# A change to a kernel

A Trainium2 kernel in raw Bass. Each change is traced through the code before it is run; then its result is given, and at the end why.

## The inputs

From the reference program:

~~~python
D_MODEL = 1024
BATCH = 1
SEQ = 512
DEPTH = 2
ATT_WIDTH = D_MODEL // 2
ATT_DIM = 64
ATT_HEADS = ATT_WIDTH // ATT_DIM
ATT_KV_HEADS = 2
KV_WIDTH = ATT_KV_HEADS * ATT_DIM
ROPE_DIM = ATT_DIM // 4
ROPE_THETA = 500000.0
CMP_BLOCK = 32
CMP_STRIDE = 16
SEL_BLOCK = 64
SEL_TOPK = 16
WINDOW = 512
Q_BLOCK = 128
FORCE_BONUS = 1.0e4
M_WIDTH = D_MODEL - ATT_WIDTH
M_HEADS = 4
M_DIM = M_WIDTH // M_HEADS
M_CHUNK = 64
M_CONV = 4
D_FF = ((8 * D_MODEL // 3 + 127) // 128) * 128
FFN_CONV = 3
RMS_EPS = 1e-6
IN_SIZES = (ATT_WIDTH, KV_WIDTH, KV_WIDTH, KV_WIDTH, KV_WIDTH, KV_WIDTH, KV_WIDTH,
            3 * ATT_HEADS, 2 * M_WIDTH, M_WIDTH, 2 * M_HEADS, M_WIDTH)
IN_COLS = sum(IN_SIZES)
kernel_name = 'hybrid_nsa_mlstm_convffn_adaln'
_drawn_inputs = setup_inputs
def setup_inputs(seed: int = 0) -> dict:
    key = jax.random.key(seed)
    ks = jax.random.split(key, 24)
    n = jax.random.normal
    L_ = DEPTH
    x = n(ks[0], (BATCH, SEQ, D_MODEL), jnp.float32)
    c = n(ks[1], (BATCH, D_MODEL), jnp.float32)
    offset = jax.random.randint(ks[2], (BATCH, 1), 0, 4096, dtype=jnp.int32)
    positions = offset + jnp.arange(SEQ, dtype=jnp.int32)[None, :]
    f_bias = jnp.linspace(3.0, 6.0, M_HEADS, dtype=jnp.float32)[None, :] + 0.1 * n(ks[3], (L_, M_HEADS))
    i_bias = 0.1 * n(ks[4], (L_, M_HEADS))
    return {
        'x': x,
        'c': c,
        'positions': positions,
        'norm1_g': 1.0 + 0.05 * n(ks[5], (L_, D_MODEL)),
        'norm2_g': 1.0 + 0.05 * n(ks[6], (L_, D_MODEL)),
        'ada_w': n(ks[7], (L_, D_MODEL, 6 * D_MODEL)) * (0.5 * D_MODEL ** -0.5),
        'ada_b': 0.02 * n(ks[8], (L_, 6 * D_MODEL)),
        'w_in': n(ks[9], (L_, D_MODEL, IN_COLS)) * D_MODEL ** -0.5,
        'cmp_pos': 0.1 * n(ks[10], (L_, 2, CMP_BLOCK, ATT_DIM)),
        'cmp_w1': n(ks[11], (L_, 2, CMP_BLOCK * ATT_DIM, ATT_DIM)) * (CMP_BLOCK * ATT_DIM) ** -0.5,
        'cmp_w2': n(ks[12], (L_, 2, ATT_DIM, ATT_DIM)) * ATT_DIM ** -0.5,
        'att_norm_g': 1.0 + 0.05 * n(ks[13], (L_, ATT_WIDTH)),
        'm_conv_w': n(ks[14], (L_, M_CONV, 2 * M_WIDTH)) * M_CONV ** -0.5,
        'm_conv_b': 0.02 * n(ks[15], (L_, 2 * M_WIDTH)),
        'm_gate_b': jnp.concatenate([i_bias, f_bias], axis=-1),
        'm_norm_g': 1.0 + 0.05 * n(ks[16], (L_, M_WIDTH)),
        'w_out': n(ks[17], (L_, D_MODEL, D_MODEL)) * D_MODEL ** -0.5,
        'ffn_up': n(ks[18], (L_, D_MODEL, 2 * D_FF)) * D_MODEL ** -0.5,
        'ffn_conv_w': n(ks[19], (L_, FFN_CONV, D_FF)) * FFN_CONV ** -0.5,
        'ffn_conv_b': 0.02 * n(ks[20], (L_, D_FF)),
        'ffn_down': n(ks[21], (L_, D_FF, D_MODEL)) * D_FF ** -0.5,
        'final_g': 1.0 + 0.05 * n(ks[22], (D_MODEL,)),
    }
def setup_inputs(seed=0):
    import zlib
    import numpy as np
    out = dict(_drawn_inputs(seed))
    spreads = {}
    factors = {'norm2_g': 2.8, 'att_norm_g': 3.295, 'm_conv_b': 8.0, 'm_norm_g': 3.756, 'ffn_conv_b': 8.0}
    for name, (base, spread) in spreads.items():
        noise = np.random.default_rng([zlib.crc32(name.encode()), seed]).standard_normal(out[name].shape)
        drawn = base * np.exp(spread * noise) if base else spread * noise
        out[name] = __import__('jax').numpy.asarray(drawn.astype(out[name].dtype))
    for name, factor in factors.items():
        out[name] = (out[name] * factor).astype(out[name].dtype)
    return out
~~~

## The kernel

This version passes the check below. Parts that the changes do not touch are left out, as marked.

~~~python
from contextlib import ExitStack
import numpy as np
import concourse.bass as bass
from concourse import mybir
dt = mybir.dt
F32, F32R, BF16 = dt.float32, dt.float32r, dt.bfloat16
ALU = mybir.AluOpType
ACT = mybir.ActivationFunctionType
AX = mybir.AxisListType
P = 128
D = 1024
T = 512
# ... lines 13 to 17 left out
NH, DH, NG = 8, 64, 2
R = NH // NG
MH, MD = 4, 128
# ... lines 21 to 31 left out
PARS = [("ada_b", 48), ("norm1_g", KD), ("norm2_g", KD), ("m_conv_w", 4 * KD), ("cmp_pos", CB),
        ("ffn_conv_b", KF), ("m_conv_b", KD), ("ffn_conv_w", 3 * KF), ("att_norm_g", KD // 2),
        ("m_norm_g", KD // 2)]
AB, N1, N2, MW, CP, FB, MB, FW, MG = (sum(n for _, n in PARS[:i]) for i in range(9))
NPAR = sum(n for _, n in PARS)
U_QKV, U_MV, U_MO, U_MQK, U_OUT, U_UP, U_DOWN, UNITS = 0, 6, 8, 10, 14, 18, 40, 52
SLOT = 2048
RAW, HI = 3, 2
AUNITS = 24
ARING = 4
EARLY = 8
DOWN_K = [(0, 8), (8, 15), (15, 22)]
# ... lines 44 to 49 stand in the diff
T_BANK = (4, 5, 7, 6)
NW = NH * TT
BH = 2
NB = NH // BH
BW = BH * TT
W_OFF = [0, 512, 896, 1152]
W_ALL = 1280
NEXT_AT = {20: 0, 21: 1, 22: 2, 23: 3, 24: 4, 26: 5, 28: 6, 30: 7}
def slot_of(u):
    return (u + (u >= U_DOWN)) % RAW
def slot_need(u):
    before = [v for v in range(u) if slot_of(v) == slot_of(u)]
    return before[-1] + 1 if before else max(v for v in range(UNITS) if slot_of(v) == slot_of(u)) - UNITS + 1
def build(nc, x, c, positions, norm1_g, norm2_g, ada_w, ada_b, w_in, cmp_pos, cmp_w1, cmp_w2,
          att_norm_g, m_conv_w, m_conv_b, m_gate_b, m_norm_g, w_out, ffn_up, ffn_conv_w,
          ffn_conv_b, ffn_down, final_g, out):
    ctx = ExitStack()
    with ctx:
        cursor = [16512]
        def place(name, shape, dtype=F32, at=None):
            size = int(np.prod(shape[1:])) * (2 if dtype == BF16 else 4)
            if at is None:
                at = cursor[0]
# ... lines 73 to 79 stand in the diff
        h_lo = place("h_lo", [P, KD, T], F32R)
        raw_at = cursor[0]
        w_raw = place("w_raw", [P, RAW, SLOT])
        w_lo = place("w_lo", [P, RAW, SLOT], F32R, at=raw_at)
        w_hi = place("w_hi", [P, HI, SLOT], F32R)
        sq = place("sq", [P, T])
        diag = place("diag", [P, TT, P], at=cursor[0] - 4 * T)
        hm_at = cursor[0]
        hm = place("hm", [P, 3, T])
# ... lines 89 to 95 stand in the diff
        ones = place("ones", [P, P])
        eps = place("eps", [P, 1])
        ms = place("ms", [P, TT])
        root = place("root", [P, TT])
        tiny = place("tiny", [P, 1])
        par_all = place("par_all", [P, 4, P])
        par = place("par", [P, NPAR])
        cact = place("cact", [P, KD])
        mod = place("mod", [P, 48])
        am = place("am", [P, 2, KD])
        cos = place("cos", [P, TT, 2, HALF])
        sin = place("sin", [P, TT, 2, HALF])
        cmask = place("cmask", [P, TT, NCP])
        gate_b = place("gate_b", [MH, L, 2])
        ada_at = cursor[0]
        a_raw = place("a_raw", [P, 2, SLOT])
        union = cursor[0]
        hid_hi = place("hid_hi", [P, KF, T], F32R)
        hid_lo = place("hid_lo", [P, KF, T], F32R)
        end = cursor[0]
# ... lines 116 to 118 left out
            def place(self, name, shape, dtype=F32):
                size = (int(np.prod(shape[1:])) * 4 + 31) // 32 * 32
                t = place(name, shape, dtype, at=self.at)
                self.at += size
                assert self.at <= self.stop, (name, self.at - self.stop)
                return t
        mix = Region(union, end)
        tok_at = mix.at
        tok = mix.place("tok", [P, NJ, TT, P])
        qk = place("qk", [P, NJ, T], F32R, at=tok_at)
        mw = place("mw", [P, 3, T], at=tok_at)
        mws = place("mws", [P, 2, W_ALL], at=tok_at + 3 * T * 4)
        v_sw = mix.place("v_sw", [P, TT, 2, NG, DH + 1])
        v_m = mix.place("v_m", [P, TT, MH, MD + 1])
        mixt_at = mix.at
        mixt = mix.place("mixt", [P, TT, D])
        a_mix = place("a_mix", [P, 2, SLOT], at=mixt_at)
        a_slot = [a_raw[:, 0, :], a_raw[:, 1, :], a_mix[:, 0, :], a_mix[:, 1, :]]
        mqk_at = mix.at
# ... lines 138 to 144 stand in the diff
        pT = place("pT", [P, TT, 2, P], at=late)
        gif = mix.place("gif", [P, TT, NGATE + 2 * MH])
        asum0 = place("asum0", [P, 2, T], at=mixt_at - 8256)
        a_mqk = place("a_mqk", [P, 2, SLOT], at=mqk_at)
        a_tok = place("a_tok", [P, 2, SLOT], at=tok_at + 16384)
        a_early = a_slot + [a[:, i, :] for a in (a_mqk, a_tok) for i in range(2)]
        xtok = place("xtok", [P, TT, D], at=tok_at)
        otok = place("otok", [P, TT, D], at=mixt_at)
        prow = place("prow", [P, 4, P], at=late)
        pos_i = place("pos_i", [P, TT], dt.int32, at=late + 4096)
        ang = place("ang", [P, TT, HALF], at=late + 4096 + 64)
        angn = place("angn", [P, TT, HALF], at=late + 4096 + 64 + 128)
        posf = place("posf", [P, TT], at=late + 4096 + 64 + 256)
        invf = place("invf", [P, HALF], at=late + 4096 + 64 + 288)
        over = place("over", [P, TT, HALF], at=late + 4096 + 64 + 320)
# ... lines 160 to 166 stand in the diff
        csc = place("csc", [P, TT, NH, NCP], at=hm_at)
        hidk = att.place("hidk", [DH, NG, NCP])
        hidv = att.place("hidv", [DH, NG, 4, NCP])
        kcmp = att.place("kcmp", [P, NG, NCP])
        vcmp = att.place("vcmp", [P, NG, R, DH])
        w2 = att.place("w2", [DH, 2, DH])
        cmx = att.place("cmx", [P, TT, NH])
        csum = att.place("csum", [P, TT, NH])
        nmx = att.place("nmx", [P, NB, TT, BH, 2])
        coef = att.place("coef", [P, 2, TT])
        acol = att.place("acol", [P, 2, TT, MH])
# ... lines 178 to 181 left out
        ffn = Region(ada_at, union)
        fy = ffn.place("fy", [P, 2, T])
        ft = ffn.place("ft", [P, 2, T])
        psum = ctx.enter_context(nc.psum_tensor("psum", [P, 8, T], F32))
# ... lines 186 to 217 left out
        s_qm0, s_qm = sem("s_qm0"), sem("s_qm")
# ... lines 219 to 261 left out
        for i, tile in enumerate(tiles):
            row = 0
            for name, src in tile:
                loads.append((i, row, src))
                where[name] = i * P + row
                row += src.shape[0]
            assert row <= P
            tile_rows.append(row)
# ... lines 270 to 373 left out
        def _(pool):
            g = nc.gpsimd
            g.memset(ident[:], 0.0)
# ... lines 377 to 379 left out
            g.memset(ones[:], 1.0)
# ... lines 381 to 383 left out
            for m in (ident, identb):
# ... lines 385 to 394 left out
            def low(l, u, i=0):
                pool.wait_ge(s_hi, l * UNITS + i * BODY + (u + 1))
                g.tensor_tensor(w_lo[:, slot_of(u), :], w_raw[:, slot_of(u), :],
                                w_hi[:, u % HI, :].bitcast(F32), ALU.subtract).then_inc(s_lo, 1)
            def low_part(l, u, n):
                pool.wait_ge(s_hi, l * UNITS + u + 1)
                g.tensor_tensor(w_lo[:, slot_of(u), 0:n], w_raw[:, slot_of(u), 0:n],
                                w_hi[:, u % HI, 0:n].bitcast(F32), ALU.subtract).then_inc(s_lo, 1)
            def square(first, norm, c8):
                pool.wait_ge(s_xu, first + c8 + 1)
                if c8 == 0:
                    pool.wait_ge(s_ss, norm)
                    g.tensor_tensor(hm[:, 2, :], xT[:, 0, :], xT[:, 0, :], ALU.mult)
                else:
                    g.tensor_tensor(sq[:], xT[:, c8, :], xT[:, c8, :], ALU.mult)
# ... lines 410 to 414 left out
                    pool.drain()
            for c8 in range(KD - 2):
                square(0, 0, c8)
            with pool.Fori(0, L) as l:
                low(l, 0)
                pool.wait_ge(s_ss, 2 * l + 1)
                low(l, 1)
                g.memset(v_sw[:, :, :, :, DH:DH + 1], 1.0)
                g.memset(v_m[:, :, :, MD:MD + 1], 1.0)
                pool.drain().then_inc(s_vone, 1)
                for u in range(2, 16):
# ... lines 426 to 433 stand in the diff
                    else:
                        low(l, u)
                for h in range(NH):
                    pool.wait_ge(s_gated, l * NH + h + 1)
                    o3 = mixt[:, :, h * DH:(h + 1) * DH]
                    for br in range(2):
                        g.tensor_tensor(o3, o3, t12[:, h % 2, br], ALU.add)
                        if br == 0:
                            pool.drain()
                    pool.drain()
                    if h >= 1:
                        pool.wait_ge(s_asq, l * NH + h)
                    g.tensor_tensor(sqb[:], o3, o3, ALU.mult).then_inc(s_comb, 1)
# ... lines 447 to 453 left out
                def hidden_low(l, f, i, idx):
                    pool.wait_ge(s_fhi, l * KF + i * BODY + (f + 1))
                    g.tensor_tensor(hid_lo[:, bass.ds(idx, 1), :], ft[:, f % 2:f % 2 + 1, :],
                                    hid_hi[:, bass.ds(idx, 1), :].bitcast(F32), ALU.subtract)\
# ... lines 458 to 478 left out
        def _(act):
            s = nc.scalar
            act.dma_start(pos_i[:], positions[0].rearrange("(t p) -> p t", p=P),
                          allow_slow_non_contiguous=True).then_inc(s_pos, 16)
            for i, row, src in sorted(loads, key=lambda x: -x[0]):
                act.dma_start(prow[row:row + src.shape[0], i, :], src).then_inc(s_par, 16)
            def rope_tables():
                act.wait_ge(s_ang, 1)
                for i in range(2):
                    s.activation(sin[:, :, i, :], ang[:], ACT.Sin)
                act.wait_ge(s_ang, 2)
                for i in range(2):
# ... lines 491 to 497 stand in the diff
                    if late is not None and i == 0:
                        act.wait_ge(s_ag, late)
                    if i == 0:
                        act.wait_ge(s_ss, norm)
                    s.activation(hm[:, i, :], xT[:, KD - 2 + i, :], ACT.Square).then_inc(s_sql, 1)
                s.activation(tiny[:], eps[:], ACT.Sqrt)
            def high(l, u, i=0, n=SLOT):
                r = slot_of(u)
                before = sum(slot_of(v) == r for v in range(u))
                per = sum(slot_of(v) == r for v in range(UNITS))
                act.wait_ge(s_w[r], l * (32 * per) + i * (32 * BODY // RAW) + 32 * (before + 1))
                act.wait_ge(s_used, l * UNITS + i * BODY + (u - 1 + CREDIT))
                s.activation(w_hi[:, u % HI, 0:n], w_raw[:, r, 0:n], ACT.Copy).then_inc(s_hi, 1)
# ... lines 511 to 529 left out
            for c8 in range(KD):
                act.wait_ge(s_xT, c8 + 1)
                s.activation(xT[:, c8, :], bank[c8 % 6], ACT.Copy).then_inc(s_xu, 1)
            last_squares(0, 0)
            with act.Fori(0, L) as l:
# ... lines 535 to 544 left out
                def high_of(j, scale):
                    act.wait_ge(s_tp, l * NJ + (j - J_K + 4 if j >= J_K else j + 8) + 1)
                    b = T_BANK[(j - J_K + 4 if j >= J_K else j + 8) % 4]
                    s.activation(qk[:, j, :], bank[b], ACT.Copy, scale=scale).then_inc(s_thi, 1)
# ... lines 549 to 553 left out
                for u in range(U_OUT):
# ... lines 555 to 561 left out
                    if u == U_MV + 1:
                        for t in range(TT):
                            projected(act, l, 3, t)
                            s.activation(v_m[:, t, :, 0:MD], bank[t].rearrange("p (h d) -> p h d", h=MH), ACT.Copy)\
                                .then_inc(s_mvev, 1)
                    if u == U_MQK + 3:
                        act.wait_ge(s_col, l + 1)
                        cols = bank[6][:, 0:2 * TT * MH].rearrange("p (i t h) -> p i t h", i=2, t=TT)
                        s.activation(acol[:, 0], cols[:, 0], ACT.Copy)
                        s.activation(acol[:, 1], cols[:, 1], ACT.Exp, scale=-1.0).then_inc(s_acol, 1)
                    if u < U_OUT - 1:
                        high(l, u + 2, n=width(u + 2))
                    if u == 1:
                        for t in range(TT):
                            projected(act, l, 0, t)
                            s.activation(tok[:, 0:NH, t, :].rearrange("p h (s d) -> p h s d", s=2),
                                         bank[t].rearrange("p (h s d) -> p h s d", h=NH, s=1)
                                         .broadcast_to([P, NH, 2, DH]), ACT.Copy).then_inc(s_qev, 1)
# ... lines 580 to 586 stand in the diff
                            if c8 >= MH:
                                s.activation(craw[c8 - MH], bank[c8 % 4], ACT.Copy).then_inc(s_craw, 1)
                    if u == U_MQK:
                        act.wait_ge(s_hid, l + 1)
                        hid_ps = bank[4][0:DH, 0:4 * NCP].rearrange("p (i g n) -> p i g n", i=2, g=NG)
                        s.activation(hidk[:, :, 0:NC], hid_ps[:, 0, :, 0:NC], ACT.Silu)
                        for gr in range(NG):
                            last = s.activation(hidv[:, gr, :, 0:NC],
                                                hid_ps[:, 1, gr:gr + 1, 0:NC].broadcast_to([DH, 4, NC]), ACT.Silu)
                        last.then_inc(s_hids, 1)
                    if u == U_MQK + 1:
                        for c8 in (0, 1):
                            conv_silu(c8)
                        act.wait_ge(s_ib, l + 1)
                        s.activation(fe[:], fe[:], ACT.Exp, scale=-1.0)
                        act.drain()
                        s.activation(fe[:], fe[:], ACT.Ln, bias=ones[0:MH, 0:1]).then_inc(s_ln, 1)
                        for t in range(TT):
                            act.wait_ge(s_csub, l * TT + t + 1)
# ... lines 606 to 611 stand in the diff
                def evacuate(h):
                    act.wait_ge(s_PV, l * NW + TT * h + TT)
                    if h:
                        act.wait_ge(s_oT, l * NH + h)
                    s.activation(ot[:], psum[0:DH + 1, 4:6, :], ACT.Copy).then_inc(s_oev, 1)
                for z in range(NW):
                    if z % TT == 1 and z > TT:
                        evacuate(z // TT - 1)
                    if z % BW == BW - 1 and z < NW - 1:
                        max_rows(z // BW + 1)
                    if z == 2:
# ... lines 623 to 633 left out
                def mixer_high(c8):
                    act.wait_ge(s_mT, l * KD + c8 + 1)
                    s.activation(h_hi[:, c8, :], bank[c8 % 4], ACT.Copy,
# ... lines 637 to 671 left out
                def hidden_step(l, f, i, idx):
# ... lines 673 to 680 left out
                    s.activation(hid_hi[:, bass.ds(idx, 1), :], ft[:, f % 2:f % 2 + 1, :], ACT.Copy)\
# ... lines 682 to 693 left out
            for c8 in range(KD):
                act.wait_ge(s_yT, c8 + 1)
                s.activation(otok[:, :, c8 * P:(c8 + 1) * P],
                             bank[c8 % 4].rearrange("p (t n) -> p t n", t=TT), ACT.Copy).then_inc(s_yev, 1)
        @block.vector
        def _(dve):
# ... lines 700 to 709 left out
            v.tensor_tensor(ang[:], posf[:].unsqueeze(2).broadcast_to([P, TT, HALF]),
                            invf[:].unsqueeze(1).broadcast_to([P, TT, HALF]), ALU.mult)
            dve.drain()
            MAGIC = 12582912.0
            v.tensor_scalar(angn[:], ang[:], float(1 / (2 * np.pi)), MAGIC, ALU.mult, ALU.add)
            dve.drain()
            v.tensor_scalar(angn[:], angn[:], MAGIC, None, ALU.subtract)
            for step in (C1, C2, C3):
                dve.drain()
                v.scalar_tensor_tensor(out=ang[:], in0=angn[:], scalar=-step, in1=ang[:], op0=ALU.mult, op1=ALU.add)
# ... lines 720 to 723 left out
            v.tensor_scalar(over[:], angn[:], PI, -float(2 * np.pi), ALU.is_gt, ALU.mult)
# ... lines 725 to 733 left out
            def rstd(n):
# ... lines 735 to 740 left out
                v.tensor_tensor(diag[:], ident[:].unsqueeze(1).broadcast_to([P, TT, P]),
                                ms[:].unsqueeze(2).broadcast_to([P, TT, P]), ALU.mult).then_inc(s_dg, 1)
                dve.wait_ge(s_rb, n + 1)
            def norm(l, n, chunks, which):
                rstd(n)
                shift = (0, 24)[which]
                for c8 in range(KD + 1):
                    if c8 < KD:
                        if c8 >= 3:
                            dve.wait_ge(s_hlo, chunks + c8 - 2)
                        v.scalar_tensor_tensor(out=hm[:, c8 % 3, :], in0=xT[:, c8, :],
                                               scalar=am[:, which, c8:c8 + 1], in1=bank[7],
                                               op0=ALU.mult, op1=ALU.mult).then_inc(s_hm, 1)
                    if c8 >= 1:
                        b = c8 - 1
                        dve.wait_ge(s_hhi, chunks + b + 1)
                        v.scalar_tensor_tensor(out=h_lo[:, b, :], in0=hm[:, b % 3, :],
                                               scalar=mod[:, shift + b:shift + b + 1],
                                               in1=h_hi[:, b, :].bitcast(F32),
                                               op0=ALU.add, op1=ALU.subtract).then_inc(s_hlo, 1)
            def x_update(l, gate, ada=None):
                for q in range(4):
# ... lines 763 to 766 left out
                    for e in range(2):
                        c8 = 2 * q + e
                        ps = (pair((q + 2) % 3) if gate == 16 else pair((q + 1) % 3))[e]
                        v.scalar_tensor_tensor(out=xT[:, c8, :], in0=ps, scalar=mod[:, gate + c8:gate + c8 + 1],
                                               in1=xT[:, c8, :], op0=ALU.mult, op1=ALU.add).then_inc(s_xu, 1)
            def multiply(j, src, sums):
                cols, dst = src.rearrange("p (k n) -> p k n", k=KD // 2), sums[:, j // 2 % 2, :]
                for kk in range(KD // 2):
                    k = j % 2 * (KD // 2) + kk
                    if k == 0:
                        last = v.tensor_scalar(dst, cols[:, kk, :], cact[:, k:k + 1], None, ALU.mult)
                    else:
                        last = v.scalar_tensor_tensor(out=dst, in0=cols[:, kk, :], scalar=cact[:, k:k + 1], in1=dst,
                                                      op0=ALU.mult, op1=ALU.add)
# ... lines 781 to 803 left out
            with dve.Fori(0, L) as l:
# ... lines 805 to 813 left out
                v.scalar_tensor_tensor(out=am[:, 0, :], in0=mod[:, 8:16], scalar=1.0, in1=par[:, N1:N1 + KD],
                                       op0=ALU.add, op1=ALU.mult)
                dve.drain().then_inc(s_mod, 1)
                norm(l, 2 * l, 2 * KD * l, 0)
                def doubled(j, t, src):
                    return v.tensor_copy(tok[:, j:j + NG, t, :].rearrange("p g (s d) -> p g s d", s=2),
                                         src.rearrange("p (g s d) -> p g s d", g=NG, s=1)
                                         .broadcast_to([P, NG, 2, DH]))
                for j in range(EARLY, 16):
                    ada(l, j)
                for i in range(TT, 3 * TT):
# ... lines 825 to 829 left out
                    ps = bank[i % PB]
                    if group == 1:
                        doubled(J_X, t, ps[:, 0:128])
                        doubled(J_X + 2, t, ps[:, 128:256])
                        doubled(J_K, t, ps[:, 256:384])
                        last = v.tensor_copy(v_sw[:, t, 0, :, 0:DH],
                                             ps[:, 384:512].rearrange("p (g d) -> p g d", g=NG))
                    else:
                        doubled(J_K + 2, t, ps[:, 0:128])
                        v.tensor_copy(v_sw[:, t, 1, :, 0:DH], ps[:, 128:256].rearrange("p (g d) -> p g d", g=NG))
                        last = v.tensor_copy(gif[:, t, :], ps[:, 256:288])
# ... lines 841 to 846 left out
                cosb, sinb = (m[:].rearrange("p t s d -> p (t s) d").unsqueeze(1)
                              .broadcast_to([P, 14, 2 * TT, HALF]) for m in (cos, sin))
                v.tensor_tensor(rt[:, 0], x1, sinb, ALU.mult)
                v.tensor_tensor(rt[:, 1], x2, sinb, ALU.mult)
                dve.drain()
                v.tensor_tensor(x1, x1, cosb, ALU.mult)
                v.tensor_tensor(x2, x2, cosb, ALU.mult)
                dve.drain()
                v.tensor_tensor(x1, x1, rt[:, 1], ALU.subtract)
                v.tensor_tensor(x2, x2, rt[:, 0], ALU.add)
                dve.drain().then_inc(s_rope, 1)
                for j in range(18, AUNITS):
                    ada(l, j)
# ... lines 860 to 865 stand in the diff
                v.scalar_tensor_tensor(out=am[:, 1, :], in0=mod[:, 32:40], scalar=1.0, in1=par[:, N2:N2 + KD],
                                       op0=ALU.add, op1=ALU.mult)
                dve.drain().then_inc(s_mod, 1)
                dve.wait_ge(s_ift, l + 1)
                v.tensor_scalar(ib[:], bank[5][0:MH, :], gate_b[:, bass.ds(l, 1), 0:1].rearrange("h a b -> h (a b)"),
                                None, ALU.add)
                v.tensor_scalar(fb[:], bank[7][0:MH, :], gate_b[:, bass.ds(l, 1), 1:2].rearrange("h a b -> h (a b)"),
                                None, ALU.add)
                dve.drain()
                v.scalar_tensor_tensor(out=fe[:], in0=fb[:], scalar=-1.0, in1=fb[:], op0=ALU.mult, op1=ALU.max)
                dve.drain().then_inc(s_ib, 1)
                for n in range(4):
                    dve.wait_ge(s_tp, l * NJ + n + 1)
                    for half in range(2):
                        p0, p1 = half * DH, (half + 1) * DH
                        src = bank[T_BANK[n]][p0:p1, :].rearrange("p (n c s) -> p n c s", s=2, c=CS // 2)
                        for ab in range(2):
                            col = CP + n // 2 * CS + ab * (CS // 2)
                            last = v.tensor_tensor(
                                xab[p0:p1, n, ab, :].rearrange("p (n c) -> p n c", c=CS // 2), src[:, :, :, half],
                                par[p0:p1, col:col + CS // 2].unsqueeze(1).broadcast_to([DH, NCP, CS // 2]),
                                ALU.add)
                    last.then_inc(s_tev, 1)
                for n in range(4):
                    dve.wait_ge(s_thi, l * (NJ - 4) + n + 1)
# ... lines 891 to 897 stand in the diff
                    low = qk[DH:P, h, :]
                    v.scalar_tensor_tensor(out=low, in0=bank[T_BANK[h % 4]][DH:P, :], scalar=DH ** -0.5,
                                           in1=low.bitcast(F32), op0=ALU.mult, op1=ALU.subtract).then_inc(s_tev, 1)
                def conv_rest(c0):
                    for k in (2, 1, 0):
                        sh = MC - 1 - k
                        for c8 in (c0, c0 + 1):
                            if k == 2 and c0 >= MH:
                                dve.wait_ge(s_craw, l * MH + c8 - MH + 1)
                            elif k == 2:
                                dve.wait_ge(s_cv1, l * 2 * MH + c8 + 1)
                            last = v.scalar_tensor_tensor(
                                out=mqk[:, c8, sh:T], in0=(bank[c8 % 4] if c0 < MH else craw[c8 - MH])[:, 0:T - sh],
                                scalar=par[:, MW + k * KD + c8:MW + k * KD + c8 + 1], in1=mqk[:, c8, sh:T],
                                op0=ALU.mult, op1=ALU.add)
# ... lines 913 to 924 left out
                for t in range(TT):
                    dve.wait_ge(s_cS, l * TT + t + 1)
                    v.tensor_tensor(csc[:, t], bank[4 + t][:, 0:NH * NCP].rearrange("p (h n) -> p h n", h=NH),
                                    cmask[:, t, :].unsqueeze(1).broadcast_to([P, NH, NCP]), ALU.add)
# ... lines 929 to 933 left out
                for t in range(TT):
                    v.tensor_tensor(csc[:, t], csc[:, t], cmx[:, t, :].unsqueeze(2).broadcast_to([P, NH, NCP]),
                                    ALU.subtract).then_inc(s_csub, 1)
                conv_rest(2)
                dve.wait_ge(s_ln, l + 1)
                one = ones[0:MH, 0:1].broadcast_to([MH, T])
                v.scalar_tensor_tensor(out=fb[:], in0=fb[:], scalar=0.0, in1=fe[:], op0=ALU.min, op1=ALU.subtract)
                dve.drain()
                v.tensor_tensor_scan(brow[:], one, fb[:], 0.0, ALU.mult, ALU.add)
                dve.drain()
                v.tensor_tensor(ib[:], ib[:], brow[:], ALU.subtract)
                dve.drain()
# ... lines 946 to 955 stand in the diff
                dve.drain()
                v.tensor_scalar(csum[:], csum[:], TINY, None, ALU.max)
                dve.drain()
                v.reciprocal(csum[:], csum[:])
                dve.drain()
                dve.wait_ge(s_gat, l + 1)
                gates = gat[:].rearrange("p t (h b) -> p t h b", b=3)
                v.tensor_tensor(csum[:], csum[:], gates[:, :, :, 0], ALU.mult)
                dve.drain()
                for i in range(2):
                    dve.wait_ge(s_cT, l * TT + 2 * i + 2)
                    v.tensor_copy(pT[:, 2 * i:2 * i + 2].rearrange("p t g q -> p (t g q)"), bank[4 + i])\
                        .then_inc(s_cTev, 1)
                for t in range(TT):
                    dve.wait_ge(s_cO, l * TT + t + 1)
                    v.tensor_tensor(mixt[:, t, 0:T].rearrange("p (h d) -> p h d", h=NH),
                                    bank[C_BANK[t]].rearrange("p (h d) -> p h d", h=NH),
                                    csum[:, t, :].unsqueeze(2).broadcast_to([P, NH, DH]), ALU.mult)\
                        .then_inc(s_cev, 1)
                def maxima(w):
# ... lines 976 to 978 left out
                    v.tensor_reduce(out=nmx[:, h // BH, t, h % BH, :], in_=psum[:, b:b + 2, 0:n],
# ... lines 980 to 982 left out
                def gated(h):
                    dve.wait_ge(s_oT, l * NH + h + 1)
                    ps = psum[:, 6:8, 0:TT * (DH + 1)].rearrange("p b (t d) -> p b t d", t=TT)
                    v.reciprocal(coef[:], ps[:, :, :, DH])
                    dve.drain()
                    v.tensor_tensor(coef[:], coef[:], gates[:, :, h, 1:3].rearrange("p t b -> p b t"), ALU.mult)
# ... lines 989 to 991 left out
                    v.tensor_tensor(t12[:, h % 2], ps[:, :, :, 0:DH],
                                    coef[:].unsqueeze(3).broadcast_to([P, 2, TT, DH]), ALU.mult)\
# ... lines 994 to 1006 left out
                def mixer_low(c8):
                    dve.wait_ge(s_mhi, l * KD + c8 + 1)
                    v.scalar_tensor_tensor(out=h_lo[:, c8, :], in0=bank[c8 % 4],
                                           scalar=par[:, MG + c8:MG + c8 + 1], in1=h_hi[:, c8, :].bitcast(F32),
                                           op0=ALU.mult, op1=ALU.subtract).then_inc(s_mlo, 1)
                def head_out(h):
                    for e in range(2):
                        dve.wait_ge(s_mO, l * 8 + 2 * h + e + 1)
                        ps = bank[6 + e][:, 0:2 * (MD + 1)].rearrange("p (t d) -> p t d", t=2)
                        v.scalar_tensor_tensor(out=den[:, e, :], in0=ps[:, :, MD], scalar=-1.0,
                                               in1=acol[:, 1, 2 * e:2 * e + 2, h], op0=ALU.mult, op1=ALU.max)
                        dve.drain()
                        v.tensor_tensor(den[:, e, :], ps[:, :, MD], den[:, e, :], ALU.max)
# ... lines 1020 to 1022 left out
                        for i in range(2):
                            t = 2 * e + i
                            last = v.scalar_tensor_tensor(
                                out=mixt[:, t, T + h * MD:T + (h + 1) * MD], in0=ps[:, i, 0:MD],
                                scalar=den[:, e, i:i + 1], in1=mixt[:, t, T + h * MD:T + (h + 1) * MD],
                                op0=ALU.mult, op1=ALU.mult)
                        last.then_inc(s_mev, 1)
                for h in range(MH):
                    for j in range(TT):
# ... lines 1032 to 1035 left out
                        v.scalar_tensor_tensor(out=mws[:, h % 2, W_OFF[j]:W_OFF[j] + n],
                                               in0=pair(z % 3)[0][:, 0:n], scalar=MSCALE, in1=mw[:, z % 3, 0:n],
                                               op0=ALU.mult, op1=ALU.mult).then_inc(s_mWS, 1)
# ... lines 1039 to 1045 left out
                    if h == 1:
# ... lines 1047 to 1049 left out
                        for t in range(TT):
                            o3 = mixt[:, t, 0:T].rearrange("p (h d) -> p h d", h=NH)
                            last = v.tensor_tensor(o3, o3, ssq2[:, t, 0:NH].unsqueeze(2).broadcast_to([P, NH, DH]),
                                                   ALU.mult)
# ... lines 1054 to 1060 left out
                for h in range(MH):
                    o3 = mixt[:, :, T + h * MD:T + (h + 1) * MD]
                    v.tensor_tensor(o3, o3, ssq2[:, :, NH + h:NH + h + 1].broadcast_to([P, TT, MD]), ALU.mult)\
# ... lines 1064 to 1068 left out
                def hidden_step(l, f, i, idx):
# ... lines 1070 to 1072 left out
                    v.scalar_tensor_tensor(out=y[:, 1:T], in0=a_ps[:, 0:T - 1],
                                           scalar=par[:, bass.ds(idx + FW + KF, 1)], in1=y[:, 1:T],
                                           op0=ALU.mult, op1=ALU.add)
                    dve.drain()
                    v.scalar_tensor_tensor(out=y[:, 2:T], in0=a_ps[:, 0:T - 2],
                                           scalar=par[:, bass.ds(idx + FW, 1)], in1=y[:, 2:T],
                                           op0=ALU.mult, op1=ALU.add).then_inc(s_y2, 1)
                    dve.wait_ge(s_z, l * KF + i * BODY + (f + 1))
                    dve.wait_ge(s_flo, l * KF + i * BODY + (f - 1 + CREDIT))
                    v.tensor_tensor(ft[:, f % 2, :], v_ps, y, ALU.mult).then_inc(s_fv, 1)
# ... lines 1083 to 1090 left out
            for c8 in range(KD):
                if c8 >= 3:
                    dve.wait_ge(s_yT, c8 - 2)
                v.scalar_tensor_tensor(out=hm[:, c8 % 3, :], in0=xT[:, c8, :],
                                       scalar=par_all[:, FROW // P, FROW % P + c8:FROW % P + c8 + 1], in1=bank[7],
                                       op0=ALU.mult, op1=ALU.mult).then_inc(s_fin, 1)
        @block.tensor
        def _(pe):
# ... lines 1099 to 1102 left out
            for i in range(4):
                n = tile_rows[i]
                last = nc.tensor.transpose(bank[7][:, i * P:i * P + n], prow[0:n, i, :], ident[0:n, 0:n])
            last.then_inc(s_prT, 1)
            pe.wait_ge(s_x, 16 * TT)
            for c8 in range(KD):
                if c8 >= 6:
                    pe.wait_ge(s_xu, c8 - 5)
                for t in range(TT):
                    last = nc.tensor.transpose(bank[c8 % 6][:, t * P:(t + 1) * P],
                                               xtok[:, t, c8 * P:(c8 + 1) * P], ident[:])
                last.then_inc(s_xT, 1)
            def ada_sums(l, g, src=asum):
                pe.wait_ge(s_asum, l * (AUNITS // 2) + g + 1)
                for i in range(4):
                    at = 4 * (g % (AUNITS // 2)) + i
                    last = m(bank[6][:, at:at + 1], src[:, g % 2, i * P:(i + 1) * P], ones[:, 0:1],
                             start=True, stop=True)
                last.then_inc(s_ag, 1)
            def sum_squares(n):
                pe.wait_ge(s_sqa, n + 1)
                for i, src in enumerate((2, 0, 1)):
                    if i:
                        pe.wait_ge(s_sql, 2 * n + i)
                    for t in range(TT):
                        last = m(bank[7][:, i * TT + t:i * TT + t + 1], hm[:, src, t * P:(t + 1) * P], ones[:, 0:1],
                                 start=True, stop=True)
                last.then_inc(s_ss, 1)
            def spread(n):
                pe.wait_ge(s_dg, n + 1)
                m(bank[7], ones[:], diag[:].rearrange("p t q -> p (t q)"), start=True, stop=True).then_inc(s_rb, 1)
            def three(ps, l_hi, l_lo, r_hi, r_lo, first, last):
                m(ps, l_hi, r_hi, start=first, stop=False)
                m(ps, l_hi, r_lo, start=False, stop=False)
                return m(ps, l_lo, r_hi, start=False, stop=last)
# ... lines 1138 to 1200 left out
            with pe.Fori(0, L) as l:
# ... lines 1202 to 1211 left out
                def transpose_chunk(n):
                    j = (J_X + n, J_K + n - 4, n - 8, n - 8)[n // 4]
# ... lines 1214 to 1221 left out
                    for t in range(TT):
                        last = nc.tensor.transpose(bank[T_BANK[n % 4]][:, t * P:(t + 1) * P], tok[:, j, t, :],
                                                   ident[:])
                    last.then_inc(s_tp, 1)
                def gate_rows():
                    pe.wait_ge(s_pev, l * 2 * TT + 2 * TT)
                    for i, b in enumerate((5, 7)):
                        for t in range(TT):
                            last = nc.tensor.transpose(bank[b][0:MH, t * P:(t + 1) * P],
                                                       gif[:, t, NGATE + i * MH:NGATE + (i + 1) * MH], ident[:])
# ... lines 1232 to 1252 left out
                def compressed_scores(t):
                    if t == 0:
                        pe.wait_ge(s_cmpev, l + 1)
                    for h in range(NH):
                        last = m(bank[4 + t][:, h * NCP:(h + 1) * NCP], qk[:, h, t * P:(t + 1) * P].bitcast(F32),
                                 kcmp[:, h // R, :], start=True, stop=True)
                    last.then_inc(s_cS, 1)
                def compressed_transposes(t):
                    pe.wait_ge(s_cexp, l * TT + TT)
                    for g in range(NG):
                        at = (t % 2) * 256 + g * P
                        last = nc.tensor.transpose(bank[4 + t // 2][:, at:at + P],
                                                   csc[:, t, g * R:(g + 1) * R, :].rearrange("p r n -> p (r n)"),
                                                   ident[:])
# ... lines 1267 to 1273 left out
                def gate_columns():
                    pe.wait_ge(s_rows, l + 1)
                    pe.wait_ge(s_cev, l * TT + 1)
                    for i, rows in enumerate((ib, mrow)):
                        for t in range(TT):
                            last = m(bank[6][:, i * 16 + t * MH:i * 16 + (t + 1) * MH],
                                     rows[:, t * P:(t + 1) * P], ident[0:MH, 0:MH], start=True, stop=True)
                    last.then_inc(s_col, 1)
                def scores(w, after_head=None):
# ... lines 1283 to 1295 left out
                    for br in range(2):
                        ps = bank[b + br]
                        m(ps[:, 0:n], qk[:, h, t * P:(t + 1) * P], qk[:, J_K + 2 * br + h // R, 0:n],
                          start=True, stop=False)
                        last = m(ps[:, t * P:n], identb[:], tri[:], start=False, stop=True)
                    last.then_inc(s_S, 1)
                def max_rows(b):
                    pe.wait_ge(s_nm, l * NW + (b + 1) * BW)
                    for h in range(BH):
                        for t in range(TT):
                            last = m(bank[6 + h][DH:DH + 2, t * P:(t + 1) * P], nmx[:, b, t, h, :], ident[:],
# ... lines 1307 to 1358 left out
                def key_scores(z):
                    h, kb = z // TT, z % TT
                    n, g = (TT - kb) * P, h // R
                    keys = slice(kb * P, (kb + 1) * P)
                    if z == 0:
                        pe.wait_ge(s_craw, l * MH + MH)
                    if z % BW == 0:
                        pe.wait_ge(s_nrow, l * NB + z // BW + 1)
                    if z == 0:
                        pe.wait_ge(s_qm0, l + 1)
                    elif kb == 0 and h >= BH:
                        pe.wait_ge(s_qm, l * (NH - BH) + h - BH + 1)
                    if z >= 2:
                        pe.wait_ge(s_exp, l * NW + z - 1)
                    for br in range(2):
# ... lines 1374 to 1380 stand in the diff
                def values(z):
                    h, kb = z // TT, z % TT
                    pe.wait_ge(s_exp, l * NW + z + 1)
                    if kb == 0:
                        if h == 0:
                            pe.wait_ge(s_nm, l * NW + BW)
                        else:
                            pe.wait_ge(s_oev, l * NH + h)
                    for br in range(2):
                        last = m(bank[4 + br][0:DH + 1, kb * P:T], v_sw[:, kb, br, h // R, :],
                                 pt[:, z % 2, br, 0:(TT - kb) * P], start=(kb == 0), stop=(kb == TT - 1),
                                 skip_group_check=True)
                    last.then_inc(s_PV, 1)
                def outputs(h):
# ... lines 1395 to 1402 left out
                    for br in range(2):
                        for t in range(TT):
                            last = nc.tensor.transpose(bank[6 + br][:, t * (DH + 1):(t + 1) * (DH + 1)],
                                                       ot[:, br, t * P:(t + 1) * P], ident[0:DH + 1, 0:DH + 1])
# ... lines 1407 to 1417 left out
                        scores(w, z // TT - 1 if z > TT and z % TT == 1 else None)
                    if z // BW + 1 < NB and z % BW == TT + 1:
                        pe.wait_ge(s_gated, l * NH + z // TT)
                        max_rows(z // BW + 1)
                    values(z)
                    if z % TT == 0 and z:
                        outputs(z // TT - 1)
                def sources(z):
                    h, j = z // TT, z % TT
                    n = (TT - j) * P
                    if z >= 3:
# ... lines 1429 to 1437 stand in the diff
                    for t in range(TT):
                        e = t // 2
                        if t % 2 == 0:
                            if h >= 1:
                                pe.wait_ge(s_mev, l * 8 + 2 * (h - 1) + e + 1)
                        for j in range(t + 1):
                            at = W_OFF[j] + (t - j) * P
                            last = m(bank[6 + e][:, (t % 2) * (MD + 1):(t % 2 + 1) * (MD + 1)],
                                     mws[:, h % 2, at:at + P], v_m[:, j, h, :], start=(j == 0), stop=(j == t))
                        if t % 2:
                            last.then_inc(s_mO, 1)
# ... lines 1449 to 1458 left out
                def mixed_chunk(c8):
# ... lines 1460 to 1462 left out
                    for t in range(TT):
                        last = nc.tensor.transpose(bank[c8 % 4][:, t * P:(t + 1) * P],
                                                   mixt[:, t, c8 * P:(c8 + 1) * P], ident[:])
# ... lines 1466 to 1518 left out
            for c8 in range(KD):
# ... lines 1520 to 1522 left out
                for t in range(TT):
                    last = nc.tensor.transpose(bank[c8 % 4][:, t * P:(t + 1) * P],
                                               hm[:, c8 % 3, t * P:(t + 1) * P], ident[:])
# ... lines 1526 to 1542 left out
~~~

## The check

Each version is built for the chip and then run in the instruction-level simulator with its race detector on. The run must end, and the outputs must be finite and agree with the reference within bounds. A version can fail by a data race, a semaphore race, a deadlock, NaN or inf, wrong values, a read of memory that it has not written, or a refusal by the build. The simulator fills memory that was never written with NaN and refuses most reads of bytes that still belong to an earlier tile. The race detector takes semaphore waits and drains, with what follows from them, as order. Queue order serves between TensorE's matmuls and transposes, except in the row-tile case below; on another engine it does not order a compute instruction's write after an earlier compute instruction's read, whatever the distance. It also counts as data races, when nothing orders them, two engines on one PSUM bank and 32-partition quadrant, reads included; two matmuls from different row tiles of one tiling mode into one bank and quadrant; and two Pool instructions in which different Q7 cores both read or both write the same 16 partitions, the cores being counted from each operand's start partition. A wait on an engine's compute instruction covers its earlier compute instructions. Most reads of SBUF or PSUM bytes last written under another tensor's name are refused, padding included.

## Change 1, to the kernel above

~~~diff
--- before.py
+++ after.py
@@ -44,6 +44,7 @@
 BODY = 6
 LOOPED = KF // BODY * BODY
 CREDIT = 2
+LOW = 32
 PB = 6
 NJ = 16
 J_K, J_X = 8, 12
@@ -73,7 +74,7 @@
                 cursor[0] += (size + 31) // 32 * 32
             return nc.alloc_sbuf_tensor_at(name, shape, dtype, offset=at)
         xT = place("xT", [P, KD, T])
-        qm = place("qm", [DH + 2, NH, T], F32R, at=cursor[0])
+        qm = place("qm", [P, NH, T], F32R, at=cursor[0])
         h_hi = place("h_hi", [P, KD, T], F32R)
         ot = place("ot", [DH + 1, 2, T], at=cursor[0])
         late_craw = place("late_craw", [P, 2, T], at=cursor[0] + 2 * 4 * T)
@@ -89,7 +90,7 @@
         asum = place("asum", [P, 2, T], at=hm_at)
         craw = [sq[:], hm[:, 2, :], late_craw[:, 0, :], late_craw[:, 1, :]]
         ident = place("ident", [P, P])
-        identr = place("identr", [MH, P], F32R)
+        pick = place("pick", [P, MH], F32R)
         identb = place("identb", [P, P], BF16)
         tri = place("tri", [P, P], BF16)
         triT = place("triT", [P, P], BF16)
@@ -138,7 +139,7 @@
         mqk = mix.place("mqk", [P, 2 * MH, T])
         xab = place("xab", [P, 4, 2, CS // 2 * NCP], at=mqk_at)
         w1 = place("w1", [P, 2, CB // 2, DH], at=mqk_at + 8192)
-        a_hi = mix.place("a_hi", [MH, T], F32R)
+        arow = mix.place("arow", [P, T], F32R)
         late = mix.at
         pt = mix.place("pt", [P, 2, 2, T])
         rt = place("rt", [P, 2, 14, 2 * TT, HALF], at=late)
@@ -160,7 +161,6 @@
         att = Region(ada_at, union)
         ib, fb, fe, brow = (att.place(n, [MH, T]) for n in ("ib", "fb", "fe", "brow"))
         mrow = fe
-        a_lo = place("a_lo", [MH, T], F32R, at=ada_at + 3 * 4 * T)
         t12 = place("t12", [P, 2, 2, TT, DH], at=ada_at)
         sqb = place("sqb", [P, TT, DH], at=ada_at + 4096)
         gat = att.place("gat", [P, TT, NGATE])
@@ -426,8 +426,8 @@
                     if u == U_OUT + 1:
                         unit_used(pool, l, U_OUT - 1)
                         for h in range(BH, NH):
-                            q = qk[0:DH, h, :].bitcast(F32)
-                            g.tensor_tensor(qm[0:DH, h, :], q, ones[0:DH, 0:1].broadcast_to([DH, T]), ALU.mult)\
+                            q = qk[:, h, :].bitcast(F32)
+                            g.tensor_tensor(qm[:, h, :], q, ones[:, 0:1].broadcast_to([P, T]), ALU.mult)\
                                 .then_inc(s_qm, 1)
                     if u in (4, 5):
                         low_part(l, u, 4 * 288)
@@ -491,7 +491,9 @@
                     last = s.activation(cos[:, :, i, :], angn[:], ACT.Sin)
                 last.then_inc(s_sin, 1)
                 act.wait_ge(s_const, 1)
-                s.activation(identr[:], ident[0:MH, :], ACT.Copy)
+                s.activation(pick[:], ident[:, 0:MH], ACT.Copy)
+                act.drain()
+                s.activation(pick[LOW:LOW + MH, :], ident[LOW:LOW + MH, LOW:LOW + MH], ACT.Copy)
             def last_squares(first, norm, late=None):
                 for i in range(2):
                     act.wait_ge(s_xu, first + KD - 1 + i)
@@ -580,7 +582,7 @@
                     if u >= U_MQK:
                         unit_used(act, l, u)
                         if u == U_OUT - 1:
-                            s.activation(qm[0:DH, 0:BH, :], qk[0:DH, 0:BH, :].bitcast(F32), ACT.Copy)\
+                            s.activation(qm[:, 0:BH, :], qk[:, 0:BH, :].bitcast(F32), ACT.Copy)\
                                 .then_inc(s_qm0, 1)
                         for c8 in (2 * (u - U_MQK), 2 * (u - U_MQK) + 1):
                             conv_first(c8)
@@ -606,6 +608,10 @@
                             s.activation(csc[:, t], csc[:, t], ACT.Exp).then_inc(s_cexp, 1)
                 def max_rows(b):
                     act.wait_ge(s_nr, l * NB + b + 1)
+                    if b:
+                        act.wait_ge(s_qm, l * (NH - BH) + BH * b)
+                    else:
+                        act.wait_ge(s_qm0, l + 1)
                     s.activation(qm[DH:DH + 2, BH * b:BH * (b + 1), :], psum[DH:DH + 2, 6:6 + BH, :], ACT.Copy)\
                         .then_inc(s_nrow, 1)
                 max_rows(0)
@@ -860,6 +866,7 @@
                 dve.wait_ge(s_ag, l * (AUNITS // 2) + AUNITS // 2)
                 v.tensor_tensor(mod[:, 16:48], bank[6][:, 16:48], par[:, AB + 16:AB + 48], ALU.add)
                 v.memset(hidk[:], 0.0)
+                v.memset(arow[:].bitcast(F32), 0.0)
                 v.memset(hidv[:], 0.0)
                 v.memset(vcmp[:], 0.0)
                 dve.drain()
@@ -891,7 +898,7 @@
                     v.tensor_tensor(qk[0:DH, J_X + n, :], bank[T_BANK[n]][0:DH, :], qk[0:DH, J_K + n, :].bitcast(F32),
                                     ALU.subtract)
                     row = DH + n // NG
-                    v.tensor_copy(qk[DH:DH + 2, J_X + n, :], ident[DH:DH + 2, row:row + 1].broadcast_to([2, T]))\
+                    v.tensor_copy(qk[DH:P, J_X + n, :], ident[DH:P, row:row + 1].broadcast_to([DH, T]))\
                         .then_inc(s_tev, 1)
                 for h in range(NH):
                     dve.wait_ge(s_thi, l * (NJ - 4) + 4 + h + 1)
@@ -946,10 +953,10 @@
                 v.tensor_tensor_scan(fb[:], one, ib[:], -3.0e38, ALU.mult, ALU.max)
                 dve.drain()
                 v.tensor_tensor(mrow[:], brow[:], fb[:], ALU.add)
-                v.tensor_scalar(a_hi[:], fb[:], -1.0, None, ALU.mult)
-                dve.drain()
-                v.scalar_tensor_tensor(out=a_lo[:], in0=fb[:], scalar=-1.0, in1=a_hi[:].bitcast(F32),
-                                       op0=ALU.mult, op1=ALU.subtract)
+                v.tensor_scalar(arow[0:MH, :], fb[:], -1.0, None, ALU.mult)
+                dve.drain()
+                v.scalar_tensor_tensor(out=arow[LOW:LOW + MH, :], in0=fb[:], scalar=-1.0,
+                                       in1=arow[0:MH, :].bitcast(F32), op0=ALU.mult, op1=ALU.subtract)
                 dve.drain().then_inc(s_rows, 1)
                 dve.wait_ge(s_cexp, l * TT + TT)
                 v.tensor_reduce(out=csum[:], in_=csc[:], axis=AX.X, op=ALU.add)
@@ -1374,7 +1381,7 @@
                         ps = bank[2 * (z % 2) + br]
                         q = qk[:, h, kb * P:T]
                         m(ps[:, 0:n], qk[:, J_K + 2 * br + g, keys], q, start=True, stop=False)
-                        m(ps[:, 0:n], qk[0:DH + 2, J_X + 2 * br + g, keys], qm[:, h, kb * P:T],
+                        m(ps[:, 0:n], qk[:, J_X + 2 * br + g, keys], qm[:, h, kb * P:T],
                           start=False, stop=False)
                         last = m(ps[:, 0:P], identb[:], triT[:], start=False, stop=True)
                     last.then_inc(s_ST, 1)
@@ -1429,9 +1436,7 @@
                         pe.wait_ge(s_mWS, l * 16 + z - 2)
                     ps, bc = pair(z % 3)
                     m(ps[:, 0:n], mqk[:, MH + h, j * P:(j + 1) * P], mqk[:, h, j * P:T], start=True, stop=True)
-                    for i, part in enumerate((a_hi, a_lo)):
-                        m(bc[:, 0:n], identr[0:MH, h:h + 1].broadcast_to([MH, P]), part[:, j * P:T],
-                          start=(i == 0), stop=False)
+                    m(bc[:, 0:n], pick[:, h:h + 1].broadcast_to([P, P]), arow[:, j * P:T], start=True, stop=False)
                     m(bc[:, 0:P], identb[:], triT[:], start=False, stop=True).then_inc(s_mS, 1)
                 def head_values(h):
                     pe.wait_ge(s_mWS, l * 16 + 4 * h + 4)
~~~

### Trace

**Step 1. The hunks in order.**
1. `LOW = 32`, a new constant.
2. `qm` grows from 66 to 128 partitions, same bytes per partition.
3. `identr` [4,128] becomes `pick` [128,4] F32R.
4. `a_hi` [4,512] becomes `arow` [128,512] F32R.
5. `a_lo` is removed.
6. Pool copies all 128 rows of `qk` into `qm`, heads 2 to 7, `s_qm`.
7. ACT fills `pick` in two writes with a drain between.
8. ACT copies all rows for heads 0 and 1, `s_qm0`.
9. `max_rows` gains waits on `s_qm` or `s_qm0`.
10. DVE memsets `arow`.
11. DVE writes one-hot columns to rows 64 to 127 of the `J_X` chunks.
12. The low part of the row goes to `arow[32:36]`.
13. The second key matmul contracts over 128 rows.
14. Two broadcast matmuls become one with K = 128.

**Step 2. Space and overlays.** `qm` has 8·512·4 = 16384 bytes, equal to `h_hi` at the same start, so it stays inside that tile. `pick` takes 32 bytes after rounding where `identr` took 512. `arow` takes 2048 bytes, as `a_hi` did, so `late` stays where it was relative to `union`. `a_lo` sat at `ada_at + 6144`, which is `brow`'s place (`ib` 0, `fb` 2048, `fe` 4096). Dropping it leaves `brow` unharmed.

Does another overlay touch `arow`? `mqk` ends at `mqk_at + 16384`; `w1` (8192 bytes at +8192) and `a_mqk` end exactly there. `rt`, `pT` and `prow` start at `late`, past `arow`. Within the mixer phase the bytes are its own.

**Step 3. Values of the key product.** Rows 66 to 127 of `qm[:, h]` now hold the low part of q, finite. The stationary operand must be zero there. `ident[DH:P, row:row + 1]` has row = 64 for n = 0, 1 and 65 for n = 2, 3. Hence the column holds a single one at partition 64 or 65 and zeros elsewhere. For br = 0 the chunk is n = 0 or 1, which picks row 64; br = 1 picks row 65. Rows 0 to 63 still give K low times q high. The product is unchanged, and `qk[DH:P, J_X + n, :]` is now wholly written under the name `qk`.

**Step 4. ACT reads `qk[64:128]` for heads 0 and 1.** Those rows come from DVE (`low = qk[DH:P, h, :]`), while the old read took only rows ACT had written. What orders the new read? At u = 11 ACT runs `act.wait_ge(s_csub, l * TT + t + 1)`. DVE issues the `s_csub` increments after the whole loop over `low` for eight heads, and a wait covers the earlier instructions. The copy is at u = 13, later on ACT. The wait at u = 11 closes it.

**Step 5. Pool reads `qk[64:128]` for heads 2 to 7.** The visible waits are `unit_used(pool, l, 13)` and Pool's preceding `low(l, 14)`. That one waits for `s_hi >= l*52 + 15`. ACT issues `high(l, 14)` at u = 12, after its `s_csub` waits at u = 11. So the chain is DVE low, `s_csub`, ACT high(14), `s_hi`, Pool. It needs no unseen line.

Writing `qm` over `h_hi` on rows 64 to 127 needs PE to be done with units up to 13. Both writers call `unit_used` for 13, and the matmuls read all partitions of `h_hi`, so the upper rows are covered as the lower ones are. Pool instructions all start at partition 0, so each Q7 core keeps its own 16 partitions.

**Step 6. `qm` rows 64 and 65 are written twice.** First by the full copy, then by `max_rows`. For b = 1 the wait is l·6 + 2; heads 2 and 3 are Pool's increments 1 and 2. For b = 2 it is 4 (heads 4, 5), for b = 3 it is 6 (heads 6, 7). For b = 0, `s_qm0 >= l + 1` is met by ACT's own earlier copy. The counts agree, at l = 1 as well. PE reads after both `s_nrow` and `s_qm` (`s_qm0` for heads 0 and 1), so it sees the maxima.

Could the new wait lock? Pool's six copies need only unit 13 used and high(14), both before ACT's z loop. Nothing in them waits for `s_nrow`. No cycle appears.

**Step 7. `pick`.** The first write gives ones at [i, i] for i below 4 and zeros elsewhere, partitions 32 to 35 included. After `act.drain()` the second puts `ident[32:36, 32:36]` there, so pick[32+i, i] = 1. Both come after `s_const`. Start partition 32 with four rows is a quadrant start. PE uses `pick` long after it has waited on later ACT increments such as `s_xu`.

**Step 8. `arow`'s memset across layers.** Its bytes lie 32768 + 4160 + 8256 + 16384 + 16384 = 77952 past `union`, inside `hid_lo` (from 45056), chunks 16 and 17. In layer 1 the memset follows layer 0's FFN. Did PE finish reading `hid_lo`? DVE's own `x_update` reads the down product from PSUM, then the new layer's norm runs, before this memset. The wait lines inside `x_update` are left out, but it consumes the final sums that contain those reads, and Pool's writes precede the reads. PE's reads of `arow` in the earlier layer precede the same point.

The first tile of bytes is whole: all 128 rows are written as `arow`, so K = 128 meets neither NaN nor another name's data.

**Step 9. The rows.** After the memset come several drains, then `arow[0:MH]` = -fb, a drain, then `arow[32:36]` = -fb - hi. Both SBUF inputs start at partition 0, so the quadrant hang of the Trainium skill's VectorE page does not apply; its model tracks output quadrant separately from input quadrant, so an output at 32 is an expected form. A drain with `s_rows` follows, and PE waits on `s_rows` in `gate_columns`. `pick[:, h]` sums rows h and 32 + h: hi plus lo. `start=True` on this matmul replaces the old i = 0; the mask still adds on the first 128 columns.

**Step 10. Operand legality.** The one unusual write is `v.memset(arow[:].bitcast(F32), 0.0)` into a tile a F32R matmul reads. Would the builder insist that every producer write F32R? Zero is exact in either form, and the Trainium skill does not say. No printed line decides it, so it remains a risk rather than a finding. The other producers, `pick`, `qm` and the rows of `arow`, write F32R.

**Step 11. Weighing.** No ordering, count or value fault was found. The riskiest new access is Pool's read of DVE's low rows, closed by `pool.wait_ge(s_hi, ...)` in `low(l, 14)` behind ACT's `s_csub` wait. The residual doubt is a build refusal over the F32 memset. The forecast is a pass.

Verdict before the run: it passes the check (chance of passing: 77 in 100).

### Result

The version passed the check. It also gave the right result on a Trainium2 chip.

## Why change 1 passed

A near version read memory that it had not written, or went out of bounds:

~~~text
RuntimeError: Attempt to read data for sbuf tensor qm_50 (id: 7) accessed memory that's potentially conflicting with
  - h_hi_51 (line 75, 
~~~

From that version to this one:

~~~diff
--- before.py
+++ after.py
@@ -427,6 +427,6 @@
                         unit_used(pool, l, U_OUT - 1)
                         for h in range(BH, NH):
-                            q = qk[0:DH, h, :].bitcast(F32)
-                            g.tensor_tensor(qm[0:DH, h, :], q, ones[0:DH, 0:1].broadcast_to([DH, T]), ALU.mult)\
+                            q = qk[:, h, :].bitcast(F32)
+                            g.tensor_tensor(qm[:, h, :], q, ones[:, 0:1].broadcast_to([P, T]), ALU.mult)\
                                 .then_inc(s_qm, 1)
                     if u in (4, 5):
@@ -583,5 +583,5 @@
                         unit_used(act, l, u)
                         if u == U_OUT - 1:
-                            s.activation(qm[0:DH, 0:BH, :], qk[0:DH, 0:BH, :].bitcast(F32), ACT.Copy)\
+                            s.activation(qm[:, 0:BH, :], qk[:, 0:BH, :].bitcast(F32), ACT.Copy)\
                                 .then_inc(s_qm0, 1)
                         for c8 in (2 * (u - U_MQK), 2 * (u - U_MQK) + 1):
@@ -609,4 +609,8 @@
                 def max_rows(b):
                     act.wait_ge(s_nr, l * NB + b + 1)
+                    if b:
+                        act.wait_ge(s_qm, l * (NH - BH) + BH * b)
+                    else:
+                        act.wait_ge(s_qm0, l + 1)
                     s.activation(qm[DH:DH + 2, BH * b:BH * (b + 1), :], psum[DH:DH + 2, 6:6 + BH, :], ACT.Copy)\
                         .then_inc(s_nrow, 1)
~~~

The easiest place to break is the second key matmul. It now reads `qm[:, h, kb * P:T]` on 128 partitions, where the old one read 66. `qm` lies on the bytes of `h_hi`, so partitions 66 to 127 need a write under the name `qm` in each layer.

Two copies supply it: `s.activation(qm[:, 0:BH, :], ...)` for heads 0 and 1, and Pool's `g.tensor_tensor(qm[:, h, :], ...)` for heads 2 to 7. The near version copied only `0:DH`, and `max_rows` added rows 64 and 65, so rows 66 to 127 stayed `h_hi`'s. Its message names `qm_50` conflicting with `h_hi_51`; that the reader is this matmul is likely, not named. The zeros in `qk[DH:P, J_X + n, :]` make those rows worthless to the sum, yet the read still happens. The deciding rule is the check's: most reads of bytes last written under another name are refused, this matmul's among them.

The full copy also writes rows 64 and 65, which `max_rows` must overwrite afterwards. The new waits order that: `s_qm >= l * (NH - BH) + BH * b`, that is 2, 4 and 6 for b = 1, 2, 3 in layer 0, and `s_qm0 >= l + 1` for b = 0.

The trace in hindsight. Step 3 decided it by noting that rows 66 to 127 of `qm` now hold the finite low part and meet zeros; step 6 closed the double write of rows 64 and 65, with counts 2, 4, 6 that recount correctly. Step 3 did not ask what those rows would hold without the wider copy, namely `h_hi`.



Step 8 rested partly on left-out `x_update` lines, and step 7 on the unseen place where the rope tables are called. The pass settles those orders for the checker and the build's acceptance of the F32 memset on `arow`, step 10's doubt. The chip run gave the right result as well.

To carry over. When a matmul's contraction is widened over a tile that overlays another, check that every added partition is written under the new name before the read, even where the other operand is zero there. If the wider fill covers rows that another engine sets, check that a wait puts that setter last.
